# Two-block network: gated branches, attention, GLU feed-forward and pooled mixing

A Trainium2 kernel in raw Bass, and a series of changes to it. Each change is traced through the code, then its result is given.

`program` calls `Net.build` twice: a draft pass lists the weight units, and a second pass uses that list as `plan`. `Queues` keeps one list per engine of functions with the tokens they wait for, and `run` turns tokens into `wait_ge` calls. `unit` streams weights ahead of use: `issue_dma` loads unit j into `raw[j % 3]`, and `issue_split` writes a rounded copy (scalar engine) and a remainder (pool) into one of three `wh` and three `wl` slots. `gemm` adds three products per k block, over two 512-column halves, into one of four `self.ps` slots. Each slot has a `free` list with the tokens of its last readers, and the next writer of the slot waits for what that list holds when the writer is recorded.

## The inputs

The reference program's inputs, by name, type and shape:

~~~text
x: float32 [1, 1024, 1024]
g_mix: float32 [1, 1024]
w_in: float32 [1, 1024, 4808]
b_gate: float32 [1, 2048]
conv_w: float32 [1, 3, 512]
w_branch_a: float32 [1, 512, 1024]
w_branch_b: float32 [1, 512, 1024]
w_out: float32 [1, 1024, 1024]
rel_bias: float32 [32, 8]
g_ffn: float32 [1, 1024]
w_ffn_gate: float32 [1, 1024, 2816]
w_ffn_up: float32 [1, 1024, 2816]
w_ffn_down: float32 [1, 2816, 1024]
g_final: float32 [1024]
c_2: float32 [1, 1024]
norm_g_2: float32 [2, 1024]
ada_w_2: float32 [2, 1024, 3072]
ada_b_2: float32 [2, 3072]
a_w_in_2: float32 [1, 1024, 4096]
a_w_group_2: float32 [1, 4, 512, 512]
a_scale_2: float32 [1, 2048]
a_w_out_2: float32 [1, 2048, 1024]
kv_norm_g_2: float32 [1024]
kv_ada_w_2: float32 [1024, 2048]
kv_ada_b_2: float32 [2048]
w_kv_2: float32 [1024, 256]
b_w_in_2: float32 [1, 1024, 2048]
b_sinks_2: float32 [1, 16]
b_w_out_2: float32 [1, 1024, 1024]
rel_bias_2: float32 [32, 16]
final_g_2: float32 [1024]
~~~

## The kernel

This version passes the check below. Parts that the changes do not touch are left out, as marked.

~~~python
import types
from contextlib import ExitStack
import numpy as np
import concourse.bass as bass
from concourse import mybir
F32 = mybir.dt.float32
FR = mybir.dt.float32r
ALU = mybir.AluOpType
ACT = mybir.ActivationFunctionType
AXX = mybir.AxisListType.X
S = 1024
NT = 8
DFF = 2816
T = 4096
BASE = 16640
MAIN = 15
NEG = -1.0e30
FUT = -3.0e38
GONE = -3.3e38
C_B, C_C, C_X, C_Q, C_KV, C_IQ, C_IK, C_GA, C_GB = 0, 512, 1024, 1536, 2048, 2176, 2688, 2760, 3784
V_GMIX, V_GFFN, V_GFIN, V_NORM, V_ADAB, V_KVG, V_KVB, V_SCALE, V_GATE, V_CONV, V_C, V_FIN2 = (
    0, 8, 16, 24, 40, 88, 96, 112, 128, 144, 156, 164)
V_ALL = 172
class Tok:
    __slots__ = ("eng", "idx", "sem", "val", "needed")
    def __init__(self, eng=None, idx=None, sem=None, val=None):
        self.eng, self.idx, self.sem, self.val, self.needed = eng, idx, sem, val, False
class Queues:
    def __init__(self):
        self.q = {e: [] for e in ("pe", "act", "dve", "pool", "sp")}
        self.dma = {}
    def op(self, eng, fn, *after):
        if fn.__closure__:
            cells = tuple(types.CellType(c.cell_contents) for c in fn.__closure__)
            fn = types.FunctionType(fn.__code__, fn.__globals__, fn.__name__, fn.__defaults__, cells)
        t = Tok(eng, len(self.q[eng]))
        self.q[eng].append((fn, flat(after), t, None))
        return t
    def load(self, out, in_, sem, *after, eng="sp"):
        self.dma[sem] = self.dma.get(sem, 0) + 16
        t = Tok(sem=sem, val=self.dma[sem])
        self.q[eng].append((lambda e: e.dma_start(out, in_), flat(after), t, sem))
        return t
    def last(self, *engs):
        return [self.q[e][-1][2] for e in engs if self.q[e]]
    def emit(self, nc, ctx):
        for q in self.q.values():
            for _, after, _, _ in q:
                for t in after:
                    t.needed = True
        sems = {e: ctx.enter_context(nc.semaphore("s_" + e)) for e in self.q}
        sems.update({d: ctx.enter_context(nc.semaphore("d_" + d)) for d in self.dma})
# ... lines 53 to 60 left out
        def run(e, name):
            seen = {}
            for fn, after, t, sem in self.q[name]:
                for a in after:
                    if seen.get(a.sem, 0) < a.val:
                        e.wait_ge(sems[a.sem], a.val)
                        seen[a.sem] = a.val
                ins = fn(e)
                if sem is not None:
                    ins.then_inc(sems[sem], 16)
# ... lines 71 to 76 left out
        def _(e):
            run(e, "sp")
        @block.tensor
        def _(e):
            run(e, "pe")
        @block.scalar
        def _(e):
            run(e, "act")
        @block.vector
        def _(e):
            run(e, "dve")
        @block.gpsimd
        def _(e):
            run(e, "pool")
def flat(x):
    out = []
    for a in x:
        if a is None:
            continue
        if isinstance(a, (list, tuple)):
            out += flat(a)
        else:
            out.append(a)
    return out
class Slot:
    def __init__(self, t, name):
        self.t, self.name, self.free = t, name, []
class Ring:
    def __init__(self, slots):
        self.slots, self.n = slots, 0
    def take(self):
        s = self.slots[self.n % len(self.slots)]
        self.n += 1
        return s
class Net:
    def __init__(self, nc, A, out, consts, plan, mem):
        self.nc, self.A, self.out, self.C, self.plan, self.mem = nc, A, out, consts, plan, mem
        self.Q = Queues()
        self.units = []
        self.n_dma = self.n_split = 0
        self.split_no = 0
        self.lo_eng = "pool"
        self.ahead = 3
    def at(self, name, tile, cols=S, dt=F32, off=0, parts=128):
        key = (name, tile, dt)
        if key not in self.mem:
            self.mem[key] = self.nc.alloc_sbuf_tensor_at(
                name, [parts, cols], dt, offset=BASE + tile * T + off)
        return self.mem[key]
    def main(self, name, i, dt=F32, cols=S, off=0):
        return self.at(name, MAIN + i, cols, dt, off)
    def dram(self, name, shape):
        if name not in self.mem:
            self.mem[name] = self.nc.dram_tensor(name, shape, F32)
        return self.mem[name].ap()
    def setup(self):
# ... lines 133 to 136 left out
        if "ps" not in self.mem:
            self.mem["ps"] = [self.nc.alloc_psum_tensor(f"ps{i}", [128, S], F32) for i in range(4)]
        self.ps = Ring([Slot(t, f"ps{i}") for i, t in enumerate(self.mem["ps"])])
        o = [0]
        def small(name, cols):
            t = self.at(name, 9, cols, off=o[0])
            o[0] += -(-4 * cols // 32) * 32
            return t
        self.ident = small("ident", 128)
        self.ones = small("ones", 128)
        self.flip = small("flip", 128)
        self.vec = small("vec", V_ALL)
        self.mod = small("mod", 64)
        self.gs = small("gs", 24)
# ... lines 151 to 162 left out
    def issue_dma(self, j):
        parts, kind, _ = self.plan[j]
        slot = self.raw[j % 3]
        for view, src in parts:
            t = self.Q.load(view(slot.t), src, f"raw{j % 3}", slot.free)
        slot.free = []
        self.loaded[j] = t
    def issue_split(self, j):
        parts, kind, cols = self.plan[j]
        if kind == "raw":
            return
        raw = self.raw[j % 3]
        wh, wl = self.wh[self.n_w % 3], self.wl[self.n_w % 3]
        self.n_w += 1
        v, h, lo = raw.t[:, 0:cols], wh.t[:, 0:cols], wl.t[:, 0:cols]
        a = self.Q.op("act", lambda e: e.activation(h, v, ACT.Copy), self.loaded[j], wh.free)
        eng = self.lo_eng
        b = self.Q.op(eng, lambda e: e.tensor_tensor(lo, v, h.bitcast(F32), ALU.subtract), a, wl.free)
        wh.free, wl.free, raw.free = [], [], [a, b]
        self.ready[j] = (wh, wl, [a, b])
    def unit(self, parts, kind="split", cols=S):
        self.units.append((parts, kind, cols))
        i = len(self.units) - 1
        if self.plan is None:
            return (self.wh[0], self.wl[0], []) if kind == "split" else (self.raw[0], [])
        while self.n_split < min(i + self.ahead, len(self.plan)) or self.n_dma < min(i + 4, len(self.plan)):
            if self.n_dma < len(self.plan) and self.n_dma < self.n_split + 3:
                if not (self.plan[self.n_dma - 3][1] == "raw" and self.n_dma - 3 >= i) or self.n_dma < 3:
                    self.issue_dma(self.n_dma)
                    self.n_dma += 1
                    continue
            if self.n_split < min(i + self.ahead, self.n_dma):
                self.issue_split(self.n_split)
                self.n_split += 1
                continue
            break
        if kind == "raw":
            return self.raw[i % 3], [self.loaded[i]]
        return self.ready[i]
    def w8(self, w, c0, n=128, k0=0, nk=8):
        src = w[k0:k0 + nk * 128, c0:c0 + n].rearrange("(k p) n -> p k n", p=128)
        return [(lambda t: t[:, 0:nk * n].rearrange("p (k n) -> p k n", k=nk), src)]
    def gemm(self, unit, nk, n, acts, col0=0, m=128):
        wh, wl, toks = unit
        ps = self.ps.take()
        WH = wh.t[:, 0:nk * n].rearrange("p (k n) -> p k n", k=nk)
        WL = wl.t[:, 0:nk * n].rearrange("p (k n) -> p k n", k=nk)
        first = list(toks) + list(ps.free)
        ps.free = []
        for k in range(nk):
            hi, lo, atok = acts[k]
            wk, lk = WH[:, k, col0:col0 + m], WL[:, k, col0:col0 + m]
            seq = [(wk, hi, 0), (wk, hi, 1), (wk, lo, 0), (wk, lo, 1), (lk, hi, 0), (lk, hi, 1)]
            for i, (w, a, h) in enumerate(seq):
                o, r = ps.t[0:m, h * 512:h * 512 + 512], a[:, h * 512:h * 512 + 512]
                t = self.Q.op("pe", lambda e, o=o, w=w, r=r, s=(k == 0 and i < 2), z=(k == nk - 1 and i >= 4):
                              e.matmul(o, w, r, start=s, stop=z), first, atok if i == 0 else None)
                first = []
        wh.free = wl.free = [t]
        return ps, t
    def split(self, src, hi, lo, *after, free=(), eng=None):
        a = self.Q.op("act", lambda e: e.activation(hi, src, ACT.Copy), after, free)
        b = self.Q.op(eng or self.lo_eng, lambda e: e.tensor_tensor(lo, src, hi.bitcast(F32), ALU.subtract),
                      a, after, free)
        return [a, b]
    def split_ps(self, src, hi, lo, *after, scale=1.0, free=()):
        a = self.Q.op("act", lambda e: e.activation(hi, src, ACT.Copy, scale=scale), after, free)
        b = self.Q.op("dve", lambda e: e.scalar_tensor_tensor(
            out=lo, in0=src, scalar=scale, in1=hi.bitcast(F32), op0=ALU.mult, op1=ALU.subtract), a, free)
        return [a, b]
    def prods(self, o, L, R, first, last, after):
        seq = [(L[0], R[0]), (L[0], R[1]), (L[1], R[0])]
        for i, (a, b) in enumerate(seq):
            t = self.Q.op("pe", lambda e, a=a, b=b, s=(first and i == 0), z=(last and i == 2):
                          e.matmul(o, a, b, start=s, stop=z), after if i == 0 else None)
        return t
    def rstd(self, X, xtok):
        Q = self.Q
        acc = self.tmp.take()
        at = None
        for j in range(NT):
            if j == 0:
                at = Q.op("act", lambda e, x=X[0]: e.activation(acc.t[:, :], x[:, :], ACT.Square),
                          xtok[0], acc.free)
            else:
                s = self.tmp.take()
                if s is acc:
                    s = self.tmp.take()
                a = Q.op("act", lambda e, x=X[j], s=s: e.activation(s.t[:, :], x[:, :], ACT.Square),
                         xtok[j], s.free)
                at = Q.op("dve", lambda e, s=s: e.tensor_tensor(acc.t[:, :], acc.t[:, :], s.t[:, :], ALU.add),
                          a, at)
                s.free = [at]
        ps = self.ps.take()
        for t in range(NT):
            m = Q.op("pe", lambda e, t=t: e.matmul(ps.t[:, t:t + 1], acc.t[:, t * 128:t * 128 + 128],
                                                   self.ones[:, 0:1], start=True, stop=True),
                     at, ps.free, self.ctok)
        ps.free = []
        a = Q.op("act", lambda e: e.activation(self.r8[:, 0:8], ps.t[:, 0:8], ACT.Sqrt,
                                               bias=self.eps[:, 0:1], scale=1.0 / S), m, Q.last("dve"))
        r = Q.op("dve", lambda e: e.reciprocal(self.r8[:, 8:16], self.r8[:, 0:8]), a)
        ps.free = [a]
        dg = self.tmp.take()
        if dg is acc:
            dg = self.tmp.take()
        d = Q.op("dve", lambda e: e.tensor_tensor(
            dg.t[:, :].rearrange("p (t c) -> p t c", t=8),
            self.ident[:, :].unsqueeze(1).to_broadcast([128, 8, 128]),
            self.r8[:, 8:16].unsqueeze(2).to_broadcast([128, 8, 128]), ALU.mult), r, dg.free)
        rb = self.ps.take()
        for h in range(2):
            m2 = Q.op("pe", lambda e, h=h: e.matmul(rb.t[:, h * 512:h * 512 + 512], self.ones[:, :],
                                                    dg.t[:, h * 512:h * 512 + 512], start=True, stop=True),
                      d, rb.free)
        rb.free = []
        acc.free, dg.free = [m], [m2]
        return rb, m2
    def scaled(self, X, xtok, rb, rtok, g, hi, lo, free, shift=None):
        Q, toks = self.Q, []
        for j in range(NT):
# ... lines 284 to 296 left out
        return toks
    def acts(self, hi, lo, toks):
        return [(h, l, t) for h, l, t in zip(hi, lo, toks)]
    def build(self):
        Q, A = self.Q, self.A
        self.loaded, self.ready, self.n_w = {}, {}, 0
        self.setup()
        C = self.C
# ... lines 305 to 331 left out
        X = [self.main(f"xt{j}", 16 + j) for j in range(NT)]
# ... lines 333 to 357 left out
        W = A["w_in"][0]
        qh = [self.main(f"qh{j}", 16 + j, FR) for j in range(4)]
        ql = [self.main(f"ql{j}", 20 + j, FR) for j in range(4)]
        KE, KO, LE, LO = (self.main(f"kp{i}", 24 + i, FR) for i in range(4))
# ... lines 362 to 392 left out
        SM = [SMt[:, off[b]:off[b + 1]] for b in range(NT)]
# ... lines 394 to 398 left out
        for b in range(2, NT):
            Wd = (b + 1) * 128
            st = dead
            for hd in range(8):
                j, odd = hd // 2, hd % 2
                K = (KO, LO) if odd else (KE, LE)
# ... lines 405 to 500 left out
        VE, VO, VLE, VLO = (self.main(f"vp{i}", i, FR) for i in range(4))
# ... lines 502 to 520 left out
        for b in range(NT):
            Wd = (b + 1) * 128
            for j in range(4):
                pts = []
                for odd in range(2):
                    hd = 2 * j + odd
                    K = (KO, LO) if odd else (KE, LE)
                    ps, t = self.logits((qh[j], ql[j]), K, b, Wd, [qt[j], ktt])
                    L = self.tmp.take()
# ... lines 530 to 541 left out
                    t = Q.op("dve", lambda e, b=b, L=L, Wd=Wd, mx=mx: e.tensor_tensor_reduce(
                        L.t[:, 0:Wd], L.t[:, 0:Wd], SM[b], 1.0, -3.0e38, ALU.add, ALU.max, mx), t, smt[b])
                    t = Q.op("dve", lambda e, mx=mx, nm=nm: e.tensor_scalar(nm, mx, -1.0, None, ALU.mult), t)
                    t = Q.op("act", lambda e, L=L, Wd=Wd, nm=nm, sm=sm: e.activation(
                        L.t[:, 0:Wd], L.t[:, 0:Wd], ACT.Exp, bias=nm, accum_out=sm), t)
                    t = Q.op("dve", lambda e, rs=rs, sm=sm: e.reciprocal(rs, sm), t)
                    t = Q.op("dve", lambda e, rs=rs, L=L, Wd=Wd: e.tensor_scalar(
                        L.t[:, 0:Wd], L.t[:, 0:Wd], rs, None, ALU.mult), t)
                    ps = self.ps.take()
                    for i in range(b + 1):
# ... lines 552 to 554 left out
                    PH, PL = ptb[odd]
                    t = self.split_ps(ps.t[:, 0:Wd], PH[:, 0:Wd], PL[:, 0:Wd], t, free=ptf[odd])
                    ps.free = t[1:]
                    pts.append((PH, PL, t))
                po = self.ps.take()
                for odd in range(2):
                    V = (VO, VLO) if odd else (VE, VLE)
                    PH, PL, pt = pts[odd]
                    for i in range(b + 1):
                        c = slice(i * 128, i * 128 + 128)
                        t = self.prods(po.t[:, 0:128], (V[0][:, c], V[1][:, c]), (PH[:, c], PL[:, c]),
                                       odd == 0 and i == 0, odd == 1 and i == b, [pt, po.free, vt])
                    ptf[odd] = [t]
                c = slice(b * 128, b * 128 + 128)
# ... lines 569 to 575 left out
        for j in range(4):
            s = self.tmp.take()
            t = Q.load(s.t[:, :], cv[j * 128:j * 128 + 128, :], "ld_" + s.name, s.free, cvt[j])
            t = self.split(s.t[:, :], ch[j][:, :], cl[j][:, :], t, free=attended)
            s.free = t
            ctk.append(t)
        mtile = [24 + j for j in range(12)] + [0, 1, 2, 3]
        mh = [self.main(f"mh{j}", mtile[j], FR) for j in range(8)]
        ml = [self.main(f"ml{j}", mtile[8 + j], FR) for j in range(8)]
        mtk = []
        self.ahead = 2
        for j in range(8):
            if j % 2 == 0:
                ua = self.unit(self.w8(A["w_branch_a"][0], 128 * j, 256, nk=4))
                ub = self.unit(self.w8(A["w_branch_b"][0], 128 * j, 256, nk=4))
            ya, ta = self.gemm(ua, 4, 256, self.acts(ch, cl, ctk), col0=128 * (j % 2))
            yb, tb = self.gemm(ub, 4, 256, self.acts(oh, ol, ott), col0=128 * (j % 2))
            s, s2 = self.tmp.take(), self.tmp.take()
            t = Q.load(s.t[:, :], gd_[j * 128:j * 128 + 128, :], "ld_" + s.name, s.free, gt[j])
            t2 = Q.load(s2.t[:, :], gd_[1024 + j * 128:1024 + j * 128 + 128, :], "ld_" + s2.name, s2.free, gt[8 + j])
            t = Q.op("dve", lambda e, s=s, ya=ya: e.tensor_tensor(s.t[:, :], ya.t[:, :], s.t[:, :], ALU.mult), t, ta)
            ya.free = [t]
            t2 = Q.op("dve", lambda e, s2=s2, yb=yb: e.tensor_tensor(s2.t[:, :], yb.t[:, :], s2.t[:, :], ALU.mult), t2, tb)
            yb.free = [t2]
            t = Q.op("dve", lambda e, s=s, s2=s2: e.tensor_tensor(s.t[:, :], s.t[:, :], s2.t[:, :], ALU.add), t, t2)
            s2.free = [t]
            t = self.split(s.t[:, :], mh[j][:, :], ml[j][:, :], t, free=attended)
            s.free = t
            mtk.append(t)
        self.ahead = 3
        branched = Q.last("pe")
        xn = [self.main(f"xm{i}", 16 + i) for i in range(NT)]
        X = [self.main(f"X{j}", 8 + j) for j in range(NT)]
        for i in range(NT):
            xl = Q.load(xn[i][:, :], A["x"][0, i * 128:(i + 1) * 128, :], f"xn{i}", branched)
            xn[i] = (xn[i], xl)
        xtok = self.transposed(xn, X, branched)
        for j in range(8):
            u = self.unit(self.w8(A["w_out"][0], 128 * j))
            ps, t = self.gemm(u, 8, 128, self.acts(mh, ml, mtk))
            t = Q.op("dve", lambda e, ps=ps, j=j: e.tensor_tensor(X[j][:, :], X[j][:, :], ps.t[:, :], ALU.add), t, xtok[j])
            ps.free = [t]
            xtok[j] = [t]
        hi = [self.main(f"bh{j}", 16 + j, FR) for j in range(NT)]
        lo = [self.main(f"bl{j}", 24 + j, FR) for j in range(NT)]
        gtile = [32, 33, 34, 35, 0, 1, 2, 3, 4, 5, 6, 7]
        self.G = Ring([Slot((self.main(f"gh{i}", gtile[i], FR), self.main(f"gl{i}", gtile[6 + i], FR)), f"g{i}")
# ... lines 623 to 625 left out
        for s in self.G.slots:
            s.free = done
        htok = self.scaled(X, xtok, rb, rtok, vec(V_GFFN), hi, lo, done)
        h = self.acts(hi, lo, htok)
        groups = [4, 4, 4, 4, 4, 2]
        base = 0
        pend = None
        for gi, gn in enumerate(groups):
            tiles = []
            for i in range(gn):
                f = base + i
                u = self.unit(self.w8(A["w_ffn_gate"][0], 128 * f))
                pg, tg = self.gemm(u, 8, 128, h)
                u = self.unit(self.w8(A["w_ffn_up"][0], 128 * f))
                pu, tu = self.gemm(u, 8, 128, h)
                tiles.append(self.glu(pg, tg, pu, tu))
                if i == 0 and pend is not None:
                    self.down(pend, A["w_ffn_down"][0], X, xtok)
# ... lines 644 to 647 left out
        for j in range(8):
            xtok[j] = [Q.op("dve", lambda e, j=j, rb=rb: e.scalar_tensor_tensor(
                out=X[j][:, :], in0=X[j][:, :], scalar=vec(V_GFIN)(j), in1=rb.t[:, :], op0=ALU.mult, op1=ALU.mult),
                xtok[j], rtok)]
        rb.free = xtok[7]
        rb, rtok = self.rstd(X, xtok)
        gs = lambda i: (lambda j: self.gs[:, 8 * i + j:8 * i + j + 1])
        md = lambda c: (lambda j: self.mod[:, c + j:c + j + 1])
        htok = self.scaled(X, xtok, rb, rtok, gs(0), hi, lo, Q.last("pe"), shift=md(0))
        h = self.acts(hi, lo, htok)
        Wi = A["a_w_in_2"][0]
        pend = None
        for g in range(4):
            pt = []
            for i in range(4):
                u = self.unit(self.w8(Wi, 512 * g + 128 * i))
                ps, t = self.gemm(u, 8, 128, h)
                pt.append(self.pooled(ps, t, g))
                if i == 0 and pend is not None:
                    self.down(pend, A["a_w_out_2"][0], X, xtok, gate=md(16))
            pacts = [(s.t[0], s.t[1], t) for s, t in pt]
            tiles = []
            def gated(i, py, ty, pz, tz):
                s = self.tmp.take()
                a = Q.op("act", lambda e: e.activation(s.t[:, :], pz.t[:, :], ACT.Silu), tz, s.free)
                pz.free = [a]
                sc = vec(V_SCALE)(4 * g + i)
                a = Q.op("dve", lambda e: e.scalar_tensor_tensor(
                    out=s.t[:, :], in0=py.t[:, :], scalar=sc, in1=s.t[:, :], op0=ALU.mult, op1=ALU.mult), a, ty)
                py.free = [a]
                gslot = self.G.take()
                t = self.split(s.t[:, :], gslot.t[0][:, :], gslot.t[1][:, :], a, free=gslot.free)
                s.free = t
                tiles.append((gslot, t))
            self.ahead = 2
            held = None
            for i in range(4):
                if i % 2 == 0:
                    uy = self.unit(self.w8(A["a_w_group_2"][0, g], 128 * i, 256, nk=4))
                py, ty = self.gemm(uy, 4, 256, pacts, col0=128 * (i % 2))
                u = self.unit(self.w8(Wi, 2048 + 512 * g + 128 * i))
                if i == 3:
                    for s, _ in pt:
                        s.free = [ty]
                    gated(*held)
                pz, tz = self.gemm(u, 8, 128, h)
                if i == 2:
                    held = (i, py, ty, pz, tz)
                else:
                    gated(i, py, ty, pz, tz)
            self.ahead = 3
            pend = (512 * g, tiles)
        self.down(pend, A["a_w_out_2"][0], X, xtok, gate=md(16))
        rb, rtok = self.rstd(X, xtok)
        htok = self.scaled(X, xtok, rb, rtok, gs(2), hi, lo, Q.last("pe"), shift=md(48))
        h = self.acts(hi, lo, htok)
        kx0, kx1, vt_ = self.main("kx0", 4), self.main("kx1", 33), self.main("vt", 34)
        pooled_done = Q.last("pe")
        u = self.unit(self.w8(A["w_kv_2"], 0))
        ps, t = self.gemm(u, 8, 128, h)
        t1 = Q.op("act", lambda e, ps=ps: e.activation(kx0[0:64, :], ps.t[0:64, :], ACT.Copy), t, pooled_done)
        t1 = Q.op("act", lambda e, ps=ps: e.activation(kx1[64:128, :], ps.t[64:128, :], ACT.Copy), t, pooled_done)
        ps.free = [t1]
        k0t = Q.load(kx0[64:128, :], kx0[0:64, :], "kx0", t1)
        k1t = Q.load(kx1[0:64, :], kx1[64:128, :], "kx1", t1)
        u = self.unit(self.w8(A["w_kv_2"], 128))
        ps, t = self.gemm(u, 8, 128, h)
        vtt = Q.op("act", lambda e, ps=ps: e.activation(vt_[:, :], ps.t[:, :], ACT.Copy), t, pooled_done)
        ps.free = [vtt]
        kv_done = Q.last("pe")
        htok = self.scaled(X, xtok, rb, rtok, gs(1), hi, lo, kv_done, shift=md(24))
        h = self.acts(hi, lo, htok)
        xs = self.dram("xs", [S, S])
        xst = [Q.load(xs[j * 128:j * 128 + 128, :], X[j][:, :], f"xs{j}", xtok[j]) for j in range(8)]
        qd = self.dram("qd", [2048, S])
        qdt = []
        for j in range(16):
            u = self.unit(self.w8(A["b_w_in_2"][0], 128 * j))
            ps, t = self.gemm(u, 8, 128, h)
            s = self.tmp.take()
            if j < 8:
                t = Q.op("act", lambda e, ps=ps, s=s: e.activation(s.t[:, :], ps.t[:, :], ACT.Copy, scale=0.125), t, s.free)
            else:
                t = Q.op("act", lambda e, ps=ps, s=s: e.activation(s.t[:, :], ps.t[:, :], ACT.Silu), t, s.free)
            ps.free = [t]
            qdt.append(Q.load(qd[j * 128:j * 128 + 128, :], s.t[:, :], "st_" + s.name, t))
            s.free = [qdt[-1]]
        qz_done = [Q.last("pe", "dve", "act"), xst, htok]
        KP = [self.main(f"k2p{i}", 16 + i, FR) for i in range(4)]
        VP = [self.main(f"v2p{i}", 20 + i, FR) for i in range(4)]
# ... lines 738 to 746 left out
        ott = [[] for _ in range(8)]
        zz = self.zero_pads([(KP[0], 64), (KP[1], 64), (KP[2], 0), (KP[3], 0)], qz_done)
        zv = self.zero_v([(VP[0], 64), (VP[1], 64), (VP[2], 0), (VP[3], 0)], qz_done)
        n = 0
        prev = qz_done
        for j in range(8):
            kvh = j // 4
            if j % 4 == 0:
                kx, kxt = ((kx0, [k0t, t1]), (kx1, [k1t, t1]))[kvh]
                kpt = []
                for half, (H, Lw) in ((0, (KP[0], KP[1])), (64, (KP[2], KP[3]))):
                    sl = slice(half, half + 64)
                    kpt += self.split(kx[sl, :], H[sl, :], Lw[sl, :], kxt, zz, free=prev, eng="dve")
                vpt = self.v_pads(vt_, VP, 64 * kvh, 128, [vtt, zv, prev])
                t2t = self.table(T2, gd, 8 + 8 * kvh, f"t2{kvh}", [gst, prev])
                T2v = T2[:, :].rearrange("p (h c) -> p h c", h=8)
                t2t = Q.op("pool", lambda e, T2v=T2v: e.affine_select(
                    out=T2v, in_=T2v, compare_op=ALU.is_ge, fill=NEG, base=128,
                    pattern=[[0, 8], [-1, 256]], channel_multiplier=1), t2t)
                t2t = Q.op("pool", lambda e, T2v=T2v: e.affine_select(
                    out=T2v, in_=T2v, compare_op=ALU.is_gt, fill=NEG, base=0,
                    pattern=[[0, 8], [1, 256]], channel_multiplier=-1), t2t)
            s = self.tmp.take()
            t = Q.load(s.t[:, :], qd[j * 128:j * 128 + 128, :], "ld_" + s.name, s.free, qdt[j])
            QH, QL = qb[j % 2]
            qt = self.split(s.t[:, :], QH[:, :], QL[:, :], t, free=qf[j % 2])
            s.free = qt
            z = self.tmp.take()
            zt = Q.load(z.t[:, :], qd[1024 + j * 128:1024 + j * 128 + 128, :], "ld_" + z.name, z.free, qdt[8 + j])
            po = None
            for hb in range(2):
                pts = []
                for odd in range(2):
                    hl = (2 * j + odd) % 8
                    K = (KP[2], KP[3]) if odd else (KP[0], KP[1])
                    ps = self.ps.take()
                    for i in range(4):
                        blk = 4 * hb + i
                        c = slice(blk * 128, blk * 128 + 128)
                        if blk == 0:
                            for w in range(2):
                                t = self.prods(ps.t[:, w * 128:w * 128 + 128], (QH[:, c], QL[:, c]),
                                               (K[0][:, 0:128], K[1][:, 0:128]), True, True, [qt, kpt, ps.free])
                        else:
                            k_ = slice(blk * 128 - 128, blk * 128 + 128)
                            t = self.prods(ps.t[:, i * 256:i * 256 + 256], (QH[:, c], QL[:, c]),
                                           (K[0][:, k_], K[1][:, k_]), True, True, [qt, kpt, ps.free])
                    L = self.tmp.take()
                    if L is z:
                        L = self.tmp.take()
# ... lines 797 to 824 left out
                    PH, PL = ptb[odd]
# ... lines 826 to 829 left out
                for i in range(4):
                    blk = 4 * hb + i
                    items = [(odd, w) for odd in range(2) for w in range(2) if not (blk == 0 and w == 0)]
                    for x, (odd, w) in enumerate(items):
                        V = (VP[2], VP[3]) if odd else (VP[0], VP[1])
# ... lines 835 to 842 left out
                po.free = [t]
                t = self.split(z.t[:, hs], oh[j][:, hs], ol[j][:, hs], t, free=[qz_done, kpt if j == 7 else None])
                ott[j] += t
            z.free = t
            qf[j % 2] = Q.last("pe")
            prev = Q.last("pe", "dve")
        att_done = Q.last("pe", "dve", "act", "pool")
        X = [self.main(f"Y{j}", 16 + j) for j in range(NT)]
        xtok = []
        for j in range(8):
            u = self.unit(self.w8(A["b_w_out_2"][0], 128 * j))
            ps, t = self.gemm(u, 8, 128, self.acts(oh, ol, ott))
            xl = Q.load(X[j][:, :], xs[j * 128:j * 128 + 128, :], f"xs{j}", att_done, xst[j])
            t = Q.op("dve", lambda e, ps=ps, j=j: e.scalar_tensor_tensor(
                out=X[j][:, :], in0=ps.t[:, :], scalar=md(40)(j), in1=X[j][:, :], op0=ALU.mult, op1=ALU.add), t, xl)
            ps.free = [t]
            xtok.append([t])
        rb, rtok = self.rstd(X, xtok)
        for j in range(8):
            xtok[j] = [Q.op("dve", lambda e, j=j, rb=rb: e.scalar_tensor_tensor(
                out=X[j][:, :], in0=X[j][:, :], scalar=vec(V_FIN2)(j), in1=rb.t[:, :], op0=ALU.mult, op1=ALU.mult),
                xtok[j], rtok)]
        rb.free = xtok[7]
        for i in range(NT):
# ... lines 867 to 871 left out
            s = self.tmp.take()
            t = Q.op("act" if i % 2 else "dve", (lambda e, s=s, ps=ps: e.activation(s.t[:, :], ps.t[:, :], ACT.Copy)) if i % 2 else
                     (lambda e, s=s, ps=ps: e.tensor_copy(s.t[:, :], ps.t[:, :])), t, s.free)
            ps.free = [t]
            s.free = [Q.load(self.out[0, i * 128:(i + 1) * 128, :], s.t[:, :], "st_" + s.name, t)]
    def transposed(self, xn, X, free):
        toks = []
        for j in range(NT):
            ps = self.ps.take()
            for i in range(NT):
                t = self.Q.op("pe", lambda e, i=i, j=j, ps=ps: e.transpose(
                    ps.t[:, i * 128:i * 128 + 128], xn[i][0][:, j * 128:j * 128 + 128], self.ident[:, :]),
                    xn[i][1], ps.free, self.ctok)
            a = self.Q.op("act", lambda e, j=j, ps=ps: e.activation(X[j][:, :], ps.t[:, :], ACT.Copy), t, free)
            ps.free = [a]
            toks.append([a])
        return toks
    def zero_pads(self, pads, after):
        return [self.Q.op("dve", lambda e, p=p, h=h: e.memset(p[h:h + 64, :].bitcast(F32), 0.0), after)
                for p, h in pads]
    def zero_v(self, pads, after):
        return [self.Q.op("pool", lambda e, p=p, h=h: e.memset(
            p[:, :].rearrange("p (i c) -> p i c", c=128)[:, :, h:h + 64].bitcast(F32), 0.0), after)
            for p, h in pads]
    def k_pads(self, kt, kt2, pads, after, sem, free):
        KE, LE, KO, LO = pads
        d = self.Q.load(kt2[64:128, :], kt[0:64, :], sem, after)
        a = self.split(kt[0:64, :], KE[0:64, :], LE[0:64, :], after, free=free, eng="dve")
        b = self.split(kt2[64:128, :], KO[64:128, :], LO[64:128, :], d, after, free=free, eng="dve")
        return [a, b]
    def v_pads(self, src, pads, row, n, after):
        VE, VLE, VO, VLO = pads
        ps = self.ps.take()
        for i in range(NT):
            t = self.Q.op("pe", lambda e, i=i, ps=ps: e.transpose(
                ps.t[:, i * 128:i * 128 + 128], src[:, i * 128:i * 128 + 128], self.ident[:, :]), after, ps.free)
        v = ps.t[:, :].rearrange("p (i c) -> p i c", c=128)[:, :, row:row + 64]
        out = []
        for H, L, c in ((VE, VLE, 0), (VO, VLO, 64)):
            h = H[:, :].rearrange("p (i c) -> p i c", c=128)[:, :, c:c + 64]
            l = L[:, :].rearrange("p (i c) -> p i c", c=128)[:, :, c:c + 64]
            t = self.Q.op("act", lambda e, h=h: e.activation(h, v, ACT.Copy), t, after)
            t = self.Q.op("dve", lambda e, h=h, l=l: e.tensor_tensor(l, v, h.bitcast(F32), ALU.subtract), t)
            out.append(t)
        ps.free = [t]
        return out
    def table(self, Tt, gd, h0, sem, after):
        Q = self.Q
        src = bass.AP(gd.tensor, gd.offset + h0 * 384, [[1, 128], [384, 8], [1, 256]])
        t = Q.load(Tt[:, :].rearrange("p (h c) -> p h c", h=8), src, sem, after)
        toks = []
        for i in range(2):
            ps = self.ps.take()
            for h in range(2):
                c = i * 1024 + h * 512
                m = Q.op("pe", lambda e, ps=ps, h=h, c=c: e.matmul(
                    ps.t[:, h * 512:h * 512 + 512], self.flip[:, :], Tt[:, c:c + 512], start=True, stop=True), t, ps.free)
            a = Q.op("act", lambda e, ps=ps, i=i: e.activation(
                Tt[:, i * 1024:i * 1024 + 1024], ps.t[:, :], ACT.Copy), m)
            ps.free = [a]
            toks.append(a)
        return toks
    def logits(self, q, K, b, Wd, after):
        ps = self.ps.take()
        c = slice(b * 128, b * 128 + 128)
        for s0 in range(0, Wd, 512):
            s1 = min(s0 + 512, Wd)
            t = self.prods(ps.t[:, s0:s1], (q[0][:, c], q[1][:, c]), (K[0][:, s0:s1], K[1][:, s0:s1]),
                           True, True, [after, ps.free])
        ps.free = []
        return ps, t
    def glu(self, pg, tg, pu, tu):
        Q = self.Q
        s = self.tmp.take()
        a = Q.op("act", lambda e: e.activation(s.t[:, :], pg.t[:, :], ACT.Silu), tg, s.free)
        pg.free = [a]
        a = Q.op("dve", lambda e: e.tensor_tensor(s.t[:, :], s.t[:, :], pu.t[:, :], ALU.mult), a, tu)
        pu.free = [a]
        g = self.G.take()
        t = self.split(s.t[:, :], g.t[0][:, :], g.t[1][:, :], a, free=g.free)
        s.free = t
        return g, t
# ... lines 954 to 975 left out
    def down(self, pend, W, X, xtok, gate=None):
        r0, tiles = pend
        nk = len(tiles)
        n = 1024 // nk
        acts = [(g.t[0], g.t[1], t) for g, t in tiles]
        for j in range(8):
            if (128 * j) % n == 0:
                u = self.unit(self.w8(W, 128 * j, n, k0=r0, nk=nk))
            ps, t = self.gemm(u, nk, n, acts, col0=(128 * j) % n)
            if gate is None:
                a = self.Q.op("dve", lambda e, ps=ps, j=j: e.tensor_tensor(
                    X[j][:, :], X[j][:, :], ps.t[:, :], ALU.add), t, xtok[j])
            else:
                a = self.Q.op("dve", lambda e, ps=ps, j=j: e.scalar_tensor_tensor(
                    out=X[j][:, :], in0=ps.t[:, :], scalar=gate(j), in1=X[j][:, :], op0=ALU.mult, op1=ALU.add),
                    t, xtok[j], self.modtok)
            ps.free = [a]
            xtok[j] = [a]
        for g, _ in tiles:
            g.free = [t]
def program(nc, A, out, consts):
    mem = {}
    draft = Net(nc, A, out, consts, None, mem)
    draft.build()
    net = Net(nc, A, out, consts, draft.units, mem)
    net.build()
    with ExitStack() as ctx:
        net.Q.emit(nc, ctx)
def constants():
    dist = np.maximum(255 - np.arange(384), 0)
    large = 16 + (np.log(np.maximum(dist, 1).astype(np.float32) / np.float32(16)) / np.float32(np.log(8.0))
                  * np.float32(16)).astype(np.int32)
    bucket = np.where(dist < 16, dist, np.minimum(large, 31))
    oneh = (np.arange(32)[:, None] == bucket[None, :]).astype(np.float32)
    t = np.arange(16)
    invc = np.stack([w / np.minimum(t + 1, w) for w in (2, 4, 8, 16)]).astype(np.float32).reshape(1, 64)
    return {"ident": np.eye(128, dtype=np.float32), "flip": np.eye(128, dtype=np.float32)[::-1].copy(), "oneh": oneh, "invc": invc}
_INS = ["x", "g_mix", "w_in", "b_gate", "conv_w", "w_branch_a", "w_branch_b", "w_out", "rel_bias", "g_ffn",
# ... lines 1014 to 1016 left out
def kernel(**inputs):
# ... lines 1018 to 1021 left out
    for name in _INS:
        a = np.ascontiguousarray(inputs[name])
        arrays[f"in_{name}"] = a
        A[name] = nc.dram_tensor(f"in_{name}", a.shape, F32, kind="ExternalInput").ap()
    for name, a in constants().items():
        arrays[f"c_{name}"] = a
        C[name] = nc.dram_tensor(f"c_{name}", a.shape, F32, kind="ExternalInput").ap()
    out = nc.dram_tensor("out_0", (1, S, 1024), F32, kind="ExternalOutput").ap()
# ... lines 1030 to 1033 left out
~~~

## The check

Each version is built for the chip and then run in the instruction-level simulator with its race detector on. The run must end, and the outputs must be finite and agree with the reference within bounds. A version can fail by a data race (a PSUM bank conflict among them), a semaphore race, a deadlock, NaN or inf, wrong values, a read of memory that it has not written, or a refusal by the build. The simulator fills memory that was never written with NaN and refuses most reads of bytes that still belong to an earlier tile.

## Change 1, to the kernel above

~~~diff
--- before.py
+++ after.py
@@ -185,7 +185,7 @@
         i = len(self.units) - 1
         if self.plan is None:
             return (self.wh[0], self.wl[0], []) if kind == "split" else (self.raw[0], [])
-        while self.n_split < min(i + self.ahead, len(self.plan)) or self.n_dma < min(i + 4, len(self.plan)):
+        while self.n_split < min(i + 3, len(self.plan)) or self.n_dma < min(i + 4, len(self.plan)):
             if self.n_dma < len(self.plan) and self.n_dma < self.n_split + 3:
                 if not (self.plan[self.n_dma - 3][1] == "raw" and self.n_dma - 3 >= i) or self.n_dma < 3:
                     self.issue_dma(self.n_dma)
~~~

The change replaces `self.ahead` by 3 in the outer `while` condition of `unit`, and leaves the inner bound on `issue_split` as it was. Two things are to be checked: whether any further `issue_dma` made while `self.ahead` is 2 finds in `slot.free` the last readers of `raw[j % 3]`, and whether the loop reaches its `break` once neither `issue_dma` nor `issue_split` may proceed.

While `self.ahead` is 2, `unit(i)` still stops splits at `n_split` = i+2. The outer test now stays true below i+3, so loads run on to the limit `self.n_dma < self.n_split + 3`, which is `n_dma` = i+5 where it was i+4. The added load is j = i+4, into the `raw` slot of unit i+1. With `n_split` at i+2, `issue_split(i+1)` is recorded and has set `raw.free` to `[a, b]`, the scalar copy and the pool subtract that read that tile. `issue_dma` passes `slot.free` to every load of the unit. The branch and group loops, and the requests that follow them, use only split units, so the slot has no other reader.

Each `continue` raises `n_dma` or `n_split` by one. At `n_split` = i+2 the inner bound refuses a split, and at `n_dma` = i+5 the first test refuses a load, so control reaches `break`. Split i is recorded by then, so `self.ready[i]` exists. The bound on splits is unchanged, so the use of `wh` and `wl` is unchanged too.

Verdict: it passes the check.

Result: the version passed the check.

## Change 2, to the kernel above

~~~diff
--- before.py
+++ after.py
@@ -602,7 +602,6 @@
             t = self.split(s.t[:, :], mh[j][:, :], ml[j][:, :], t, free=attended)
             s.free = t
             mtk.append(t)
-        self.ahead = 3
         branched = Q.last("pe")
         xn = [self.main(f"xm{i}", 16 + i) for i in range(NT)]
         X = [self.main(f"X{j}", 8 + j) for j in range(NT)]
~~~

The change deletes the `self.ahead = 3` that follows the branch loop, so the look-ahead stays at two until the group loop sets it again. Two things are to be checked: whether `self.ready[i]` is filled whenever `unit` returns a split unit at this look-ahead, and whether the waits on `wh.free`, `wl.free` and `slot.free` stay satisfiable in the resulting order of the engine queues.

At look-ahead two the loop in `unit(i)` ends in one of two ways. If the outer test fails, `n_split` is at least `min(i + 2, len(self.plan))`, which exceeds i. If `break` is reached, `n_split` is at least `min(i + 2, self.n_dma)`. A load is refused there because `n_dma` is at least `n_split + 3`, because the plan is used up, or because `n_dma - 3 >= i`; each case again leaves `n_split` above i. So split i is recorded and `self.ready[i]` is filled.

`unit(i)` issues split i+1 into the slots of unit i-2. From `w_out` up to the group loop's `self.ahead = 2`, the printed code records every `gemm` of a unit before requesting the next, `down` with its two or four per unit included; behind that line the look-ahead was two already. `wh.free` therefore holds the last matmul's token, and the TensorE page of the Trainium skill says that matmuls complete in program order.

A load j needs split j-3 recorded, so `slot.free` is filled. Every token waited for comes from an operation recorded earlier, and each queue keeps recording order, so no circle of waits can close.

Verdict: it passes the check.

Result: the version passed the check.

## Change 3, on top of change 1

~~~diff
--- before.py
+++ after.py
@@ -116,7 +116,6 @@
         self.n_dma = self.n_split = 0
         self.split_no = 0
         self.lo_eng = "pool"
-        self.ahead = 3
     def at(self, name, tile, cols=S, dt=F32, off=0, parts=128):
         key = (name, tile, dt)
         if key not in self.mem:
@@ -191,7 +190,7 @@
                     self.issue_dma(self.n_dma)
                     self.n_dma += 1
                     continue
-            if self.n_split < min(i + self.ahead, self.n_dma):
+            if self.n_split < min(i + 3, self.n_dma):
                 self.issue_split(self.n_split)
                 self.n_split += 1
                 continue
@@ -583,7 +582,6 @@
         mh = [self.main(f"mh{j}", mtile[j], FR) for j in range(8)]
         ml = [self.main(f"ml{j}", mtile[8 + j], FR) for j in range(8)]
         mtk = []
-        self.ahead = 2
         for j in range(8):
             if j % 2 == 0:
                 ua = self.unit(self.w8(A["w_branch_a"][0], 128 * j, 256, nk=4))
@@ -602,7 +600,6 @@
             t = self.split(s.t[:, :], mh[j][:, :], ml[j][:, :], t, free=attended)
             s.free = t
             mtk.append(t)
-        self.ahead = 3
         branched = Q.last("pe")
         xn = [self.main(f"xm{i}", 16 + i) for i in range(NT)]
         X = [self.main(f"X{j}", 8 + j) for j in range(NT)]
@@ -666,36 +663,35 @@
                 if i == 0 and pend is not None:
                     self.down(pend, A["a_w_out_2"][0], X, xtok, gate=md(16))
             pacts = [(s.t[0], s.t[1], t) for s, t in pt]
+            yt = []
+            for i in range(4):
+                if i % 2 == 0:
+                    uy = self.unit(self.w8(A["a_w_group_2"][0, g], 128 * i, 256, nk=4))
+                u = self.unit(self.w8(Wi, 2048 + 512 * g + 128 * i))
+                py, ty = self.gemm(uy, 4, 256, pacts, col0=128 * (i % 2))
+                if i == 3:
+                    for s, _ in pt:
+                        s.free = [ty]
+                pz, tz = self.gemm(u, 8, 128, h)
+                yt.append((py, ty, pz, tz))
+                if i == 0:
+                    first = yt[0]
+            last_y = yt[3][1]
+            for s, _ in pt:
+                s.free = [last_y]
             tiles = []
-            def gated(i, py, ty, pz, tz):
+            for i, (py, ty, pz, tz) in enumerate(yt):
                 s = self.tmp.take()
-                a = Q.op("act", lambda e: e.activation(s.t[:, :], pz.t[:, :], ACT.Silu), tz, s.free)
+                a = Q.op("act", lambda e, s=s, pz=pz: e.activation(s.t[:, :], pz.t[:, :], ACT.Silu), tz, s.free)
                 pz.free = [a]
-                sc = vec(V_SCALE)(4 * g + i)
-                a = Q.op("dve", lambda e: e.scalar_tensor_tensor(
-                    out=s.t[:, :], in0=py.t[:, :], scalar=sc, in1=s.t[:, :], op0=ALU.mult, op1=ALU.mult), a, ty)
+                a = Q.op("dve", lambda e, s=s, py=py, g=g, i=i: e.scalar_tensor_tensor(
+                    out=s.t[:, :], in0=py.t[:, :], scalar=vec(V_SCALE)(4 * g + i), in1=s.t[:, :],
+                    op0=ALU.mult, op1=ALU.mult), a, ty)
                 py.free = [a]
                 gslot = self.G.take()
                 t = self.split(s.t[:, :], gslot.t[0][:, :], gslot.t[1][:, :], a, free=gslot.free)
                 s.free = t
                 tiles.append((gslot, t))
-            self.ahead = 2
-            held = None
-            for i in range(4):
-                if i % 2 == 0:
-                    uy = self.unit(self.w8(A["a_w_group_2"][0, g], 128 * i, 256, nk=4))
-                py, ty = self.gemm(uy, 4, 256, pacts, col0=128 * (i % 2))
-                u = self.unit(self.w8(Wi, 2048 + 512 * g + 128 * i))
-                if i == 3:
-                    for s, _ in pt:
-                        s.free = [ty]
-                    gated(*held)
-                pz, tz = self.gemm(u, 8, 128, h)
-                if i == 2:
-                    held = (i, py, ty, pz, tz)
-                else:
-                    gated(i, py, ty, pz, tz)
-            self.ahead = 3
             pend = (512 * g, tiles)
         self.down(pend, A["a_w_out_2"][0], X, xtok, gate=md(16))
         rb, rtok = self.rstd(X, xtok)
~~~

The change fixes the look-ahead at three, removes `self.ahead`, and records all eight group `gemm` calls before the four gating steps that read their results. Two things are to be checked: whether each `self.ps` slot is taken again only after its previous result's readers are recorded in `ps.free`, and whether the `wh` and `wl` slots of `uy` keep their contents until its second `gemm`.

`self.ps` has four slots, and the new loop takes eight before any gating step. `py` of i = 2 takes the slot of the first `py`, where `gemm` left `ps.free = []` and no reader is recorded, so it overwrites an unread result. For `uy` as unit m, `u` is requested as m+1 before the first `gemm(uy, ...)`. At look-ahead three that records split m+3 into the slots of `uy`. Both places are faults, but both lie in the group loop.

The branch loop stands ahead of it on the PE queue, and its `self.ahead = 2` is deleted as well. Let its first `ua` be unit n. `unit(n)` records splits through n+2. `unit(n+1)`, for `ub`, records split n+3, which takes the `wh` slot of n. `issue_split(n)` had emptied `wh.free`, and no `gemm` on `ua` has refilled it, so the scalar copy waits only for its load. The matmuls of `gemm(ua, ...)` wait for split n and read `wh` unordered against that copy. PE meets this read before any group matmul.

Verdict: it fails with a data race.

Result: the version failed with a data race.

~~~text
RaceCondition: Single-core race (core 0)
READ(wh2_54) without proper synchronization with prior op WRITE(wh2_54) which is Activation instruction #330, but this READ is only synchronized with Activation instructions through #325.
Prior Instruction I-17204 : ACT Activation wait:S[d_raw0]>=576 out=[dt.float32r@wh2_54_set:[[1024, 128], [1, 1024]]] in=[dt.float32@raw0_49_set:[[1024, 128], [1, 1024]], 0, 1, 0] func=ActivationFunctionType.Copy  update:S[s_act]++1
Current Instruction I-5985 :  PE Matmult wait:S[s_pool]>=97 out=[dt.float32@ps3_set:[[1024, 128], [1, 512]]] in=[dt.float32r@ch0_144_set:[[1024, 128], [1, 512]], dt.float32r@wh2_54_set:[[1024, 128], [1, 128]]] start_tensor_calc=True stop_tensor_calc=False tile_size=(128, 128) tile_position=(0, 0) 
~~~
